# A change to a kernel

A Trainium2 kernel in Tile. Each change is traced through the code before it is run; then its result is given, and at the end why.

## The inputs

From the reference program:

~~~python
D_MODEL = 1024
BATCH = 1
SEQ = 512
DEPTH = 2
CTX_LEN = 256
GRID_W = 64
D_FF = 2816
N_MOD = 9
EPS = 1e-6
ROPE_BASE = 10000.0
Q_BLOCK = 128
MLA_HEADS = 8
MLA_NOPE = 64
MLA_ROPE = 32
MLA_V = 64
MLA_Q_LORA = 384
MLA_KV_LORA = 256
CONV_CH = 512
CONV_WIDTH = 31
HEAD_DIM = 64
GQA_HEADS = 8
GQA_KV_HEADS = 2
NA_HEADS = 8
WIN_H = 8
WIN_W = 16
EVEN_KV_COLS = MLA_KV_LORA + MLA_ROPE
EVEN_CONV_OFF = EVEN_KV_COLS + MLA_Q_LORA
EVEN_COLS = EVEN_CONV_OFF + 2 * CONV_CH
GQA_KV_W = GQA_KV_HEADS * HEAD_DIM
GQA_Q_W = GQA_HEADS * HEAD_DIM
NA_W = NA_HEADS * HEAD_DIM
ODD_KV_COLS = 2 * GQA_KV_W + 2 * NA_W
ODD_COLS = ODD_KV_COLS + GQA_Q_W + NA_W
MIX_OUT = MLA_HEADS * MLA_V + CONV_CH
kernel_name = "hybrid_conv_mla_gqa_natten_dit_block"
_drawn_inputs = setup_inputs
def setup_inputs(seed: int = 0) -> dict:
    key = jax.random.key(seed)
    k_x, k_c, k_ctx, k_cc, k_layers = jax.random.split(key, 5)
    inputs = {
        "x": jax.random.normal(k_x, (BATCH, SEQ, D_MODEL), jnp.float32),
        "c": jax.random.normal(k_c, (BATCH, D_MODEL), jnp.float32),
        "ctx": jax.random.normal(k_ctx, (BATCH, CTX_LEN, D_MODEL), jnp.float32),
        "c_ctx": jax.random.normal(k_cc, (D_MODEL,), jnp.float32),
    }
    layer_keys = jax.random.split(k_layers, DEPTH)
    for i in range(DEPTH):
        inputs.update(_layer_params(layer_keys[i], i))
    return inputs
def setup_inputs(seed=0):
    import zlib
    import numpy as np
    out = dict(_drawn_inputs(seed))
    spreads = {}
    factors = {'ctx': 3.265,
     'l0_mod_b': 3.49,
     'l0_ffn1_norm': 8.0,
     'l0_mix_norm': 8.0,
     'l0_mla_q_norm': 8.0,
     'l0_mla_w_uq': 3.418,
     'l0_mla_kv_norm': 8.0,
     'l0_mla_q_gain': 8.0,
     'l0_mla_k_gain': 8.0,
     'l0_conv_glu_b': 29.136,
     'l0_conv_dw_b': 30.141,
     'l0_conv_ln_g': 41.557,
     'l0_conv_ln_b': 38.529,
     'l0_ffn2_norm': 8.0,
     'l1_mod_b': 4.047,
     'l1_ffn1_norm': 8.0,
     'l1_mix_norm': 8.0,
     'l1_gqa_q_gain': 26.163,
     'l1_gqa_k_gain': 8.0,
     'l1_na_q_gain': 8.0,
     'l1_na_k_gain': 8.0,
     'l1_na_rpb': 57.869,
     'l1_ffn2_norm': 31.92}
    for name, (base, spread) in spreads.items():
        noise = np.random.default_rng([zlib.crc32(name.encode()), seed]).standard_normal(out[name].shape)
        drawn = base * np.exp(spread * noise) if base else spread * noise
        out[name] = __import__('jax').numpy.asarray(drawn.astype(out[name].dtype))
    for name, factor in factors.items():
        out[name] = (out[name] * factor).astype(out[name].dtype)
    return out
~~~

## The kernel

This version passes the check below. Parts that the changes do not touch are left out, as marked.

~~~python
from contextlib import ExitStack
import numpy as np
import concourse.bass as bass
import concourse.tile as tile
from concourse import mybir
F32 = mybir.dt.float32
F32R = mybir.dt.float32r
AF = mybir.ActivationFunctionType
ALU = mybir.AluOpType
AX = mybir.AxisListType
D = 1024
DFF = 2816
NF = DFF // 128
NL = 512
NC = 256
NT = NL + NC
EPS = 1e-6
CHUNKS = (8, 7, 7)
AREA = 1540
AREA_D = 1626
YW = NL + NC + 45
CW = NL + NC + 15
C1 = NL + 15
MLA_SCALE = 96.0 ** -0.5
HD_SCALE = 64.0 ** -0.5
NEG = -1.0e30
TAPS0 = 50
TAPT = (0, 1, 2, 3, 5)
_COLS = {}
# ... lines 30 to 44 left out
class Kern:
    def __init__(self, tc, es, ins, out, dbg=None):
# ... lines 47 to 49 left out
        self.I = ins
# ... lines 51 to 54 left out
        pool = lambda n, b, **k: es.enter_context(tc.tile_pool(name=n, bufs=b, **k))
        const = pool("const", 1)
        self.wr = pool("wr", 2)
        self.mr = pool("mr", 2)
        self.ws = pool("ws", 3)
        self.tmp = pool("tmp", 8)
        self.tmq = pool("tmq", 3)
        self.st = pool("st", 8)
# ... lines 63 to 65 left out
        self.pss = pool("pss", 2, space=bass.MemoryType.PSUM)
        nc = self.nc
        cols = _cols()
        self.small = const.tile([128, cols["_n"][0]], F32, name="small")
        nc.scalar.dma_start(self.small, ins["small"])
        self.sT = const.tile([128, 8, 32], F32, name="sT")
        nc.scalar.dma_start(self.sT, ins["cT"])
        self.sl = pool("sl", 1)
        self.rb = const.tile([128, NT], F32, name="rb")
        self.acc = const.tile([128, NT], F32, name="acc")
        self.mod = [const.tile([128, 72, 2], F32, name=f"mod{i}") for i in range(2)]
        self.am = const.tile([128, 8, 2], F32, name="am")
        self.hg = const.tile([128, 8, 2], F32, name="hg")
        self.ones = const.tile([128, 128], F32, name="ones")
        nc.vector.memset(self.ones, 1.0)
        self.epst = const.tile([128, 1], F32, name="epst")
        nc.vector.memset(self.epst, EPS)
        self.identr = const.tile([128, 128], F32R, name="identr")
        nc.vector.tensor_copy(self.identr, self.col("ident"))
        self.gcomb = const.tile([128, 1], F32, name="gcomb")
        self.nagq = const.tile([128, 64], F32, name="nagq")
        nc.scalar.activation(self.sT, self.sT, AF.Silu)
        self.evflip = 0
    def col(self, name):
        o, n = _cols()[name]
        return self.small[:, o:o + n]
    def nm(self, p):
        self.uid += 1
        return f"{p}{self.uid}"
    def area(self, tag):
        w = AREA_D if tag[0] == "D" else AREA
        return self.sl.tile([128, w], F32, name=self.nm(tag + "_"), tag=tag)
    def rows(self, tags, w, n=8, per=2):
        if isinstance(tags, str):
            tags = [tags + str(i) for i in range(4)]
        ts = [self.area(t) for t in tags[:(n + per - 1) // per]]
        return [ts[i // per][:, (i % per) * w:(i % per + 1) * w] for i in range(n)]
    def t768(self):
        return self.tmp.tile([128, CW + 1], F32, name=self.nm("t"), tag="t")[:, :NT]
    def stat(self, n):
        if n <= 8:
            return self.sts.tile([128, 8], F32, name=self.nm("sm"), tag="sm")[:, :n]
        return self.st.tile([128, 96], F32, name=self.nm("st"), tag="st")[:, :n]
    def pda(self):
        return self.psa.tile([128, 1024], F32, name=self.nm("pa"), tag="pa")
    def pdb(self):
        return self.psb.tile([128, 1024], F32, name=self.nm("pb"), tag="pb")
    def pd(self):
        self.pdn += 1
        return self.pdb() if self.pdn % 3 == 0 else self.pda()
    def p1(self):
        return self.pss.tile([128, 512], F32, name=self.nm("p1"), tag="p1")
    def mm(self, out, l, r, st, sp):
        self.nc.tensor.matmul(out, l.bitcast(F32R), r.bitcast(F32R), start=st, stop=sp)
    def mmf(self, out, l, r, st, sp):
        self.nc.tensor.matmul(out, l, r, start=st, stop=sp)
    def tt(self, o, a, b, op, e=None):
        (e or self.nc.vector).tensor_tensor(o, a, b, op=op)
    def stt(self, o, a, s, b, op0, op1):
        self.nc.vector.scalar_tensor_tensor(o, a, s, b, op0=op0, op1=op1)
    def raw(self, src, n):
        r = self.wr.tile([128, 1024], F32, name=self.nm("r"), tag="r")[:, :n]
        self.nc.sync.dma_start(r, src)
        return r
    def unit(self, src, n):
        r = self.raw(src, n)
        hi = self.ws.tile([128, 1024], F32R, name=self.nm("wh"), tag="wh")[:, :n]
        lo = self.ws.tile([128, 1024], F32R, name=self.nm("wl"), tag="wl")[:, :n]
        self.nc.scalar.copy(hi, r)
        self.tt(lo, r, hi.bitcast(F32), ALU.subtract)
        return hi, lo
    def pcopy(self, o, a, s=1.0):
        self.nc.gpsimd.tensor_scalar(o, a, s, 1.0, op0=ALU.mult, op1=ALU.mult)
    def evac(self, o, a):
        self.evflip ^= 1
        if self.evflip:
            self.nc.scalar.copy(o, a)
        else:
            self.nc.vector.tensor_copy(o, a)
    def split(self, hi, lo, src, he="act"):
        hr = hi.bitcast(F32R)
        if he == "act":
            self.nc.scalar.copy(hr, src)
        elif he == "pool":
            self.pcopy(hr, src)
        else:
            self.nc.vector.tensor_copy(hr, src)
        self.tt(lo.bitcast(F32R), src, hi, ALU.subtract)
# ... lines 154 to 187 left out
    def mod_unit(self, both=False):
# ... lines 189 to 193 left out
        if both and k % 2:
            u = self.wr.tile([128, 1024], F32, name=self.nm("r"), tag="r")
        else:
            u = self.mr.tile([128, 1024], F32, name=self.nm("m"), tag="m")
# ... lines 198 to 215 left out
    def bg(self, n=1):
        for _ in range(n):
            if self.mq:
                self.mod_unit()
    def finish_part(self):
        while self.mk:
            self.mod_unit()
    def need(self, L, m):
        while (L, m) in self.mq:
            self.mod_unit()
    def set_am(self, L, j, m):
        g = self.col(f"nrm{L}")[:, j * 8:(j + 1) * 8].unsqueeze(2).broadcast_to((128, 8, 2))
        self.stt(self.am, self.mod[L][:, m * 8:(m + 1) * 8, :], 1.0, g, ALU.add, ALU.mult)
    def segs(self, lat_only):
        return ((0, NL, 0),) if lat_only else ((0, NL, 0), (NL, NT, 1))
    def sq_acc(self, d, nt):
        x = self.xv[d][:, :nt]
        if d == 0:
            self.nc.scalar.activation(self.acc[:, :nt], x, AF.Square)
        else:
            t = self.t768()[:, :nt]
            self.nc.scalar.activation(t, x, AF.Square)
            self.tt(self.acc[:, :nt], self.acc[:, :nt], t, ALU.add, self.nc.gpsimd)
    def prep(self, d, lat_only):
        for a, b, v in self.segs(lat_only):
            s = self.am[:, d, v:v + 1]
            self.pcopy(self.xh[d][:, a:b].bitcast(F32R), self.xv[d][:, a:b], s)
            self.stt(self.xl[d][:, a:b].bitcast(F32R), self.xv[d][:, a:b], s, self.xh[d][:, a:b], ALU.mult, ALU.subtract)
    def prep_shift(self, L, m, lat_only):
        W = 514 if lat_only else 770
        self.xh = self.rows("B", W)
        self.xl = self.rows("C", W)
        sh = self.mod[L][:, m * 8:(m + 1) * 8, :]
        for d in range(8):
            sd = sh[:, d, 0:1].broadcast_to((128, 2)) if lat_only else sh[:, d, :]
            self.split(self.xh[d][:, W - 2:W], self.xl[d][:, W - 2:W], sd, "dve")
    def ffn(self, win, wout, lat_only, after=None, hooks=None):
# ... lines 253 to 259 left out
        for ci, n in enumerate(CHUNKS):
            hh = self.rows("D", nt, n)
            hl = self.rows("E", nt, n)
            for j in range(n):
# ... lines 264 to 282 left out
                if lat_only:
                    v2 = lambda p: p.rearrange("p (b n) -> p b n", b=2)[:, :, :256]
                    r2 = lambda p: p[:, :512].rearrange("p (b n) -> p b n", b=2)
                else:
                    v2 = lambda p: p[:, :768]
                    r2 = lambda p: p
                self.tt(r2(sg), v2(pg), r2(self.rb), ALU.mult)
                self.tt(r2(up), v2(pu), r2(self.rb), ALU.mult)
# ... lines 291 to 296 left out
            for d in range(8):
                sz = n * 128
                wh, wl = self.unit(wout[off:off + 128 * sz].rearrange("(p q) -> p q", p=128), sz)
                if not (ci == len(CHUNKS) - 1 and d > 5):
                    self.bg()
                off += 128 * sz
                p = self.pd()
                og = ((0, 512, 0),) if lat_only else ((0, 512, 0), (512, 768, 512))
                for k in range(n):
                    ks = slice(k * 128, (k + 1) * 128)
                    for i, (w, h) in enumerate(((wh, hh), (wh, hl), (wl, hh))):
                        for a, b, o in og:
                            self.mm(p[:, o:o + b - a], w[:, ks], h[k][:, a:b], k == 0 and i == 0, k == n - 1 and i == 2)
                for a, b, v in self.segs(lat_only):
                    self.stt(self.xv[d][:, a:b], p[:, a:b], self.hg[:, d, v:v + 1], self.xv[d][:, a:b], ALU.mult, ALU.add)
                if ci == len(CHUNKS) - 1 and after is not None:
                    after(d)
            if (ci, "end") in hooks:
                hooks[(ci, "end")]()
    def set_hg(self, L, m, f):
        self.nc.vector.tensor_scalar(self.hg, self.mod[L][:, m * 8:(m + 1) * 8, :], f, None, op0=ALU.mult)
    def mix_h(self, L, m):
        hh = self.rows("B", NT)
        hl = self.rows("C", NT)
        for d in range(8):
            t = self.t768()
            for a, b, v in self.segs(False):
                self.stt(t[:, a:b], self.xv[d][:, a:b], self.am[:, d, v:v + 1], self.rb[:, a:b], ALU.mult, ALU.mult)
            for a, b, v in self.segs(False):
                sh = self.mod[L][:, m * 8 + d, v:v + 1]
                self.nc.scalar.activation(hh[d][:, a:b].bitcast(F32R), t[:, a:b], AF.Identity, bias=sh)
                self.stt(hl[d][:, a:b].bitcast(F32R), t[:, a:b], sh, hh[d][:, a:b], ALU.add, ALU.subtract)
        self.hh, self.hl = hh, hl
    def sweep(self, src, off, N, kper, tiles):
# ... lines 331 to 334 left out
        while k < 8:
            kn = min(kper, 8 - k)
            wh, wl = self.unit(src[:, off + k * N:off + (k + kn) * N], kn * N)
            for kk in range(kn):
                ws = slice(kk * N, (kk + 1) * N)
                for i, t in enumerate(tiles):
                    ts = slice(t * 128, (t + 1) * 128)
                    for j, (h, w) in enumerate(((self.hh, wh), (self.hl, wh), (self.hh, wl))):
                        self.mm(pt[i], h[k + kk][:, ts], w[:, ws], k + kk == 0 and j == 0, k + kk == 7 and j == 2)
            k += kn
        return pt
    def up_tile(self, ps, hi, lo, t, ws, c0, N):
        n = len(ws)
        ts = slice(t * 128, (t + 1) * 128)
        for k in range(n):
            wh, wl = ws[k]
            for j, (h, w) in enumerate(((hi, wh), (lo, wh), (hi, wl))):
                self.mm(ps[:, :N], h[k][:, ts], w[:, c0:c0 + N], k == 0 and j == 0, k == n - 1 and j == 2)
    def pin(self, ins):
        self.tc.keep_in_program_order(ins)
    def flow(self, items):
        nc = self.nc
        pin = self.pin
        st = {}
        N = len(items)
        for i in range(N + 3):
            if i < N:
                S, n = items[i][:2]
                ps, bias = S()
            if 2 <= i < N + 2:
                P, _, m = st[i - 2]
                pt = self.pdb()
                for k in range(m // 128):
                    ks = slice(k * 128, (k + 1) * 128)
                    pin(nc.tensor.transpose(pt[:, ks], P[:, ks], self.col("ident")))
                PT = self.t768()
                pin(nc.scalar.copy(PT[:, :m], pt[:, :m]))
                st[i - 2] = PT
            if i < N:
                if bias is not None:
                    pin(nc.vector.tensor_tensor(ps[:, 0:256], ps[:, 0:256], bias, op=ALU.add))
                nm = self.stat(1)
                pin(nc.vector.tensor_reduce(nm, ps[:, :n], axis=AX.X, op=ALU.max, negate=True))
                P = self.t768()
                sm = self.stat(1)
                pin(nc.scalar.activation(P[:, :n], ps[:, :n], AF.Exp, bias=nm, accum_out=sm))
                st[i] = (P, sm, n)
            if 1 <= i < N + 1:
                P, sm, m = st[i - 1]
                ri = self.stat(1)
                pin(nc.vector.reciprocal(ri, sm))
                pin(nc.gpsimd.tensor_scalar(P[:, :m], P[:, :m], ri, 1.0, op0=ALU.mult, op1=ALU.mult))
            if i >= 3:
                items[i - 3][2](st.pop(i - 3))
            if i < N:
                for f in items[i][3]:
                    f()
    def pair_values(self, PT, second, col, v0, v1):
        if self.po is None:
            self.po = self.p1()
        self.PTs.append(PT)
        if not second:
            return
        n = len(v0)
        for kt in range(n):
            for i, v in enumerate((v0[kt], v1[kt])):
                self.pin(self.nc.tensor.matmul(self.po[i * 64:(i + 1) * 64, col:col + 128], v,
                                               self.PTs[i][:, kt * 128:(kt + 1) * 128], start=(kt == 0),
                                               stop=(kt == n - 1), tile_position=(0, i * 64)))
        self.PTs = []
    def put_heads(self, o, h, po, last):
        r = slice((h % 2) * 64, (h % 2) * 64 + 64)
        n = o.shape[-1] // 256
        ov = o.rearrange("p (a b n) -> p a b n", b=2, n=128)
        pv = po.rearrange("p (a n) -> p a n", a=n)
        self.pin(self.nc.vector.tensor_copy(ov[r, :, 0, :], pv[0:64]))
        self.pin(self.nc.vector.tensor_copy(ov[r, :, 1, :], pv[64:128]))
        if last:
            self.po = None
    def rope_tables(self, gname, cname, sname, n, h):
        T = self.t768()[:, :4 * n * h].rearrange("p (i t j) -> p i t j", i=4, t=n)
        g = self.col(gname)
        cs = self.col(cname).rearrange("p (t j) -> p t j", t=n)
        sn = self.col(sname).rearrange("p (t j) -> p t j", t=n)
        g1 = g[:, :h].unsqueeze(1).broadcast_to((128, n, h))
        g2 = g[:, h:2 * h].unsqueeze(1).broadcast_to((128, n, h))
        for i, (a, b) in enumerate(((g1, cs), (g2, sn), (g1, sn), (g2, cs))):
            self.tt(T[:, i, :, :], b, a, ALU.mult)
        return T
    def conv_unit(self, c):
        nc = self.nc
        pp = []
        for gu in range(2):
            wh, wl = self.unit(self.I["wconv"][c * 2 + gu], 1024)
            p = self.pd()
            pp.append(p)
            for k in range(8):
                ks = slice(k * 128, (k + 1) * 128)
                for i, (w, x) in enumerate(((wh, self.hh), (wh, self.hl), (wl, self.hh))):
                    for a, b in ((0, 512), (512, 768)):
                        self.mm(p[:, a:b], w[:, ks], x[k][:, a:b], k == 0 and i == 0, k == 7 and i == 2)
        sg = self.t768()
        gb = self.col("glub")
# ... lines 438 to 442 left out
    def conv_taps(self, c, lo, hi, pool, pin=lambda i: i):
        nc = self.nc
        y = self.yb[c]
        cv = self.cv[c]
        dw = self.col("dw")[:, c * 31:(c + 1) * 31]
        for w in range(lo, hi):
            yw = y[:, w:w + CW]
            if w == 0:
                nc.scalar.activation(cv, yw, AF.Identity, bias=self.col("dwb")[:, c:c + 1], scale=dw[:, 0:1])
            elif pool:
                t = self.tmp.tile([128, CW + 1], F32, name=self.nm("t"), tag="t")[:, :CW]
                nc.scalar.activation(t, yw, AF.Copy, scale=dw[:, w:w + 1])
                nc.gpsimd.tensor_tensor(cv, cv, t, op=ALU.add)
            else:
                pin(nc.vector.scalar_tensor_tensor(cv, yw, dw[:, w:w + 1], cv, op0=ALU.mult, op1=ALU.add))
    def conv_ln(self):
        nc = self.nc
# ... lines 460 to 473 left out
        hi = self.rows(["D0", "D1"], NT, 4)
        lo = self.rows(["E1", "E2"], NT, 4)
# ... lines 476 to 487 left out
    def even_mixer(self):
# ... lines 489 to 530 left out
        for nat, hi, lo, n, gn in ((natA, ckh, ckl, 2, "kvg"), (natB, cqh, cql, 3, "qg")):
            for k in range(n):
# ... lines 533 to 535 left out
                g = self.col(gn)[:, k:k + 1]
                nc.scalar.activation(hi[k].bitcast(F32R), p[:, :768], AF.Copy, scale=g)
                self.stt(lo[k].bitcast(F32R), p[:, :768], g, hi[k], ALU.mult, ALU.subtract)
        hv = lambda a: a.rearrange("p (h e) -> p h e", e=96)
        K = [hv(a) for a in self.rows("A", NT, 6)]
        V = self.rows("C", 512, 6, 3)
        wk = [self.unit(self.I["wukv"][k], 1024) for k in range(2)]
        h8 = lambda a: a.rearrange("p (h e) -> p h e", h=8)
        for t in range(6):
            p = self.pd()
            self.up_tile(p, ckh, ckl, t, wk, 0, 512)
            self.up_tile(p[:, 512:1024], ckh, ckl, t, wk, 512, 512)
            nc.vector.tensor_copy(K[t][:, :, 0:64], h8(p[:, 0:512]))
            nc.scalar.copy(V[t], p[:, 512:1024])
            sq = self.t768()
            nc.scalar.activation(sq[:, 0:512], p[:, 0:512], AF.Square)
            sK = self.stat(8)
            nc.vector.tensor_reduce(sK, h8(sq[:, 0:512]), axis=AX.X, op=ALU.add)
            rK = self.rstd(sK, 8, 1.0 / 64)
            self.tt(K[t][:, :, 0:64], K[t][:, :, 0:64], rK.unsqueeze(2).broadcast_to((128, 8, 64)), ALU.mult, nc.gpsimd)
        self.tt(kr, kr, v2(rA, 1).unsqueeze(2).broadcast_to((128, 6, 32)), ALU.mult)
        gk = self.col("gkr")
        self.tt(kr[:, 4:6, :], kr[:, 4:6, :], gk.unsqueeze(1).broadcast_to((128, 2, 32)), ALU.mult)
        T = self.rope_tables("gkr", "cosm", "sinm", 4, 16)
        tm = [self.t768()[:, 0:64].rearrange("p (t j) -> p t j", t=4) for _ in range(4)]
        x1, x2 = kr[:, 0:4, 0:16], kr[:, 0:4, 16:32]
        for i, x in enumerate((x1, x2, x1, x2)):
            self.tt(tm[i], x, T[:, i, :, :], ALU.mult)
        self.tt(x1, tm[0], tm[1], ALU.subtract)
        self.tt(x2, tm[2], tm[3], ALU.add)
        for t in range(6):
            self.evac(K[t][:, :, 64:96], kr[:, t, :].unsqueeze(1).broadcast_to((128, 8, 32)))
        Q = [hv(a) for a in self.rows(["E0", "E1", "C2"], NT, 6)]
        ws = [self.unit(self.I["wuq"][k], 768) for k in range(3)]
        T = self.rope_tables("gqr", "cosm", "sinm", 4, 16)
        gq = self.col("gqr")
        for t in range(6):
            p = self.pd()
            self.up_tile(p, cqh, cql, t, ws, 0, 512)
            self.up_tile(p[:, 512:768], cqh, cql, t, ws, 512, 256)
            nc.scalar.copy(Q[t][:, :, 0:64], h8(p[:, 0:512]))
            nc.scalar.copy(Q[t][:, :, 64:96], h8(p[:, 512:768]))
            sq = self.t768()
            nc.scalar.activation(sq, p[:, 0:768], AF.Square)
            sQ = self.stat(16)
            nc.vector.tensor_reduce(sQ[:, 0:8], h8(sq[:, 0:512]), axis=AX.X, op=ALU.add)
            nc.vector.tensor_reduce(sQ[:, 8:16], h8(sq[:, 512:768]), axis=AX.X, op=ALU.add)
            rQ = self.rstd(sQ, 16, [(lambda a: a[:, 0:8], 1.0 / 64), (lambda a: a[:, 8:16], 1.0 / 32)], MLA_SCALE)
            self.tt(Q[t][:, :, 0:64], Q[t][:, :, 0:64], rQ[:, 0:8].unsqueeze(2).broadcast_to((128, 8, 64)), ALU.mult, nc.gpsimd)
            self.tt(Q[t][:, :, 64:96], Q[t][:, :, 64:96], rQ[:, 8:16].unsqueeze(2).broadcast_to((128, 8, 32)), ALU.mult)
            if t >= 4:
                self.tt(Q[t][:, :, 64:96], Q[t][:, :, 64:96], gq.unsqueeze(1).broadcast_to((128, 8, 32)), ALU.mult)
                continue
            tm = [self.t768()[:, 0:128].rearrange("p (h j) -> p h j", h=8) for _ in range(4)]
            x1, x2 = Q[t][:, :, 64:80], Q[t][:, :, 80:96]
            for i, x in enumerate((x1, x2, x1, x2)):
                self.tt(tm[i], x, T[:, i, t, :].unsqueeze(1).broadcast_to((128, 8, 16)), ALU.mult, nc.gpsimd)
            self.tt(x1, tm[0], tm[1], ALU.subtract, nc.gpsimd)
            self.tt(x2, tm[2], tm[3], ALU.add, nc.gpsimd)
        taps = [(2, w) for w in range(31)] + [(3, w) for w in range(31)] + [(1, w) for w in range(14, 31)]
        n0 = TAPS0
# ... lines 597 to 599 left out
        O = self.rows(["B3", "C3"], NT, 4)
        bufs = [self.rows(t, NT, 4) for t in (["A3", "E3"], ["E2", "B0"], ["B1", "B2"])]
        def quarter(h, j):
            kth, ktl, qth, qtl = (b[0:96, :] for b in bufs[h % 3])
            p = self.p1()[0:96, 0:384]
            nat, hi, lo = (K, kth, ktl) if j < 2 else (Q, qth, qtl)
            t0 = (j % 2) * 3
            cs = slice(t0 * 128, t0 * 128 + 384)
            hi, lo = hi[:, cs], lo[:, cs]
            for t in range(3):
                self.pin(nc.tensor.transpose(p[:, t * 128:(t + 1) * 128], nat[t0 + t][:, h, :], self.col("ident")))
            g = self.gcomb[0:96, :] if j < 2 else self.ones[0:96, 0:1]
            self.pin(nc.scalar.activation(hi.bitcast(F32R), p, AF.Copy, scale=g))
            self.pin(nc.vector.scalar_tensor_tensor(lo.bitcast(F32R), p, g, hi, op0=ALU.mult, op1=ALU.subtract))
        def mk(h, t):
            gs, n = (((0, 512, 0), (512, 768, 512)), 768) if t < 4 else (((512, 768, 0),), 256)
            kt0, nk = (0, 6) if t < 4 else (4, 2)
            def S():
                kth, ktl, qth, qtl = (b[0:96, :] for b in bufs[h % 3])
                ts = slice(t * 128, (t + 1) * 128)
                s = self.pda()
                for j, (q, k) in enumerate(((qth, kth), (qtl, kth), (qth, ktl))):
                    for a, b, o in gs:
                        self.pin(nc.tensor.matmul(s[:, o:o + b - a], q[:, ts].bitcast(F32R), k[:, a:b].bitcast(F32R),
                                                  start=j == 0, stop=j == 2))
                return s, None
            def V_(PT):
                vs = [V[kt0 + kt][:, h * 64:(h + 1) * 64] for kt in range(nk)]
                self.pair_values(PT, t % 2, (t // 2) * 128, vs, vs)
                if t == 5:
                    self.put_heads(O[h // 2], h, self.po[:, 0:384], True)
            ex = []
            if 1 <= t <= 4 and h < 7:
                ex.append(lambda: quarter(h + 1, t - 1))
            def tap():
                if taps:
                    c, w = taps.pop(0)
                    self.conv_taps(c, w, w + 1, False, self.pin)
            if t in TAPT:
                ex.append(tap)
            return S, n, V_, ex
        for j in range(4):
            quarter(0, j)
        self.flow([mk(h, t) for h in range(8) for t in range(6)])
        for c, w in taps:
            self.conv_taps(c, w, w + 1, False)
        ch, cl = self.conv_ln()
        oh = self.rows(["D2", "D3"], NT, 4)
        ol = self.rows(["E0", "E3"], NT, 4)
        for j in range(4):
            self.split(oh[j], ol[j], O[j])
        return list(zip(oh, ol)) + list(zip(ch, cl))
    def rope_q(self, x, T, nh):
        tm = [self.t768()[:, 0:nh * 32].rearrange("p (h j) -> p h j", h=nh) for _ in range(4)]
        x1, x2 = x[:, :, 0:32], x[:, :, 32:64]
        e = (self.nc.vector, self.nc.gpsimd, self.nc.vector, self.nc.gpsimd)
        for i, y in enumerate((x1, x2, x1, x2)):
            self.tt(tm[i], y, T[i].unsqueeze(1).broadcast_to((128, nh, 32)), ALU.mult, e[i])
        self.tt(x1, tm[0], tm[1], ALU.subtract)
        self.tt(x2, tm[2], tm[3], ALU.add, self.nc.gpsimd)
    def head_stats(self, src, dst, sq, nh):
        self.nc.scalar.activation(sq[:, :nh * 64], src, AF.Square)
        self.nc.vector.tensor_reduce(dst, sq[:, :nh * 64].rearrange("p (h e) -> p h e", h=nh), axis=AX.X, op=ALU.add)
    def odd_mixer(self):
        nc = self.nc
        A0, A1, D2, D3, E2, E3 = (self.area(n) for n in ("A0", "A1", "D2", "D3", "E2", "E3"))
        h8 = lambda a: a.rearrange("p (h e) -> p h e", h=8)
        cq = [h8(A0[:, 512 * t:512 * (t + 1)]) for t in range(3)] + [h8(A1[:, 0:512])]
        ck = A1[:, 512:1280].rearrange("p (t h e) -> p t h e", t=6, h=2)
        nk = [h8(a) for a in self.rows(["A2", "A3"], 512, 6, 3)]
        nv = self.rows(["D0", "D1"], 512, 6, 3)
        nq = [h8(D2[:, 512 * t:512 * (t + 1)]) for t in range(3)] + [h8(D3[:, 0:512])]
        cv = D3[:, 512:1280].rearrange("p (t n) -> p t n", t=6)
        bias = self.rows(["E0", "E1"], 384, 8, 4)
        v64 = E2[:, 0:1536].rearrange("p (t n) -> p t n", t=3)
        mask = E3[:, 0:1024].rearrange("p (b y) -> p b y", b=4)
        nc.scalar.dma_start(mask, self.I["mask"].rearrange("p (b y) -> p b y", b=4))
        for h in range(8):
            nc.scalar.dma_start(bias[h], self.I["rpbT"][:, h * 384:(h + 1) * 384])
        W = self.I["wodd"]
        hv = lambda a, n: a.rearrange("p (h e) -> p h e", h=n)
        pt = self.sweep(W, 0, 512, 2, range(4))
        sq_ = self.stat(32)
        for t in range(4):
            nc.vector.tensor_copy(cq[t], hv(pt[t], 8))
            self.head_stats(pt[t], sq_[:, t * 8:(t + 1) * 8], self.t768(), 8)
        pt = self.sweep(W, 4096, 256, 4, range(6))
        sk_ = self.stat(12)
        for t in range(6):
            nc.vector.tensor_copy(ck[:, t], hv(pt[t][:, 0:128], 2))
            nc.scalar.copy(cv[:, t], pt[t][:, 128:256])
            self.head_stats(pt[t][:, 0:128], sk_[:, t * 2:(t + 1) * 2], self.t768(), 2)
        rq = self.rstd(sq_, 32, 1.0 / 64, HD_SCALE)
        rk = self.rstd(sk_, 12, 1.0 / 64)
        T = self.rope_tables("gqq", "cosh", "sinh", 4, 32)
        for t in range(4):
            self.tt(cq[t], cq[t], rq[:, t * 8:(t + 1) * 8].unsqueeze(2).broadcast_to((128, 8, 64)), ALU.mult)
            self.rope_q(cq[t], [T[:, i, t, :] for i in range(4)], 8)
        T = self.rope_tables("gqk", "cosh", "sinh", 4, 32)
        for t in range(6):
            self.tt(ck[:, t], ck[:, t], rk[:, t * 2:(t + 1) * 2].unsqueeze(2).broadcast_to((128, 2, 64)), ALU.mult)
            if t < 4:
                self.rope_q(ck[:, t], [T[:, i, t, :] for i in range(4)], 2)
            else:
                self.tt(ck[:, t], ck[:, t], self.col("gqk").unsqueeze(1).broadcast_to((128, 2, 64)), ALU.mult)
        pt = self.sweep(W, 6144, 512, 2, range(6))
        snk = self.stat(48)
        for t in range(6):
            nc.vector.tensor_copy(nk[t], hv(pt[t], 8))
            self.head_stats(pt[t], snk[:, t * 8:(t + 1) * 8], self.t768(), 8)
        pt = self.sweep(W, 10240, 512, 2, range(6))
# ... lines 711 to 715 left out
        pt = self.sweep(W, 14336, 512, 2, range(4))
        snq = self.stat(32)
        for t in range(4):
            nc.vector.tensor_copy(nq[t], hv(pt[t], 8))
            self.head_stats(pt[t], snq[:, t * 8:(t + 1) * 8], self.t768(), 8)
        kk4 = self.rows("B", NT, 4)
        KH, KL = kk4[0::2], kk4[1::2]
        C2 = self.area("C2")
        QT = self.rows("C", 512, 6, 3) + [C2[:, 0:512], C2[:, 512:1024]]
        for g in range(2):
# ... lines 726 to 728 left out
            for r in range(2):
                nc.scalar.copy(kdv[0][:, :, r, :].bitcast(F32R), src)
            for r in range(2):
                self.tt(kdv[1][:, :, r, :].bitcast(F32R), src, kdv[0][:, :, 0, :], ALU.subtract)
            for s, dst in ((0, KH[g]), (1, KL[g])):
                p = self.pd()
                for t in range(6):
                    nc.tensor.transpose(p[:, t * 128:(t + 1) * 128].bitcast(F32R), kd[s][:, t * 128:(t + 1) * 128].bitcast(F32R), self.identr)
                self.evac(dst.bitcast(F32R), p[:, :768])
        for hp in range(4):
            p = self.pd()
            for i in range(2):
                h = hp * 2 + i
                pk = self.t768()
                pv = pk[:, 0:512].rearrange("p (t s e) -> p t s e", t=4, s=2)
                for t in range(4):
                    self.split(pv[:, t, 0, :], pv[:, t, 1, :], cq[t][:, h, :], "pool")
                for t in range(4):
                    nc.tensor.transpose(p[:, i * 512 + t * 128:i * 512 + (t + 1) * 128].bitcast(F32R),
                                        pk[:, t * 128:(t + 1) * 128].bitcast(F32R), self.identr)
                self.evac(QT[h].bitcast(F32R), p[:, i * 512:(i + 1) * 512])
        rnk = self.rstd(snk, 48, 1.0 / 64)
        rnq = self.rstd(snq, 32, 1.0 / 64, HD_SCALE)
        self.tt(self.nagq, self.col("naq"), self.col("nak"), ALU.mult)
        for t in range(6):
            self.tt(nk[t], nk[t], rnk[:, t * 8:(t + 1) * 8].unsqueeze(2).broadcast_to((128, 8, 64)), ALU.mult, nc.gpsimd)
            if t < 4:
                self.tt(nq[t], nq[t], rnq[:, t * 8:(t + 1) * 8].unsqueeze(2).broadcast_to((128, 8, 64)), ALU.mult, nc.gpsimd)
                self.tt(nq[t], nq[t], self.nagq.unsqueeze(1).broadcast_to((128, 8, 64)), ALU.mult, nc.gpsimd)
        A0, A1, B2 = (self.area(n) for n in ("A0", "A1", "B2"))
        Og = [A0[:, 512 * j:512 * (j + 1)] for j in range(3)] + [A1[:, 0:512]]
        On = [B2[:, 512 * j:512 * (j + 1)] for j in range(3)] + [A1[:, 512:1024]]
        r5 = lambda a, o: a[:, o:o + 512]
        B3, C3 = self.area("B3"), self.area("C3")
        kqs = [(C3[:, 0:768], r5(B3, 0), r5(B3, 512)), (C3[:, 768:1536], r5(B3, 1024), r5(C2, 1024))]
        pk = {}
        def na_split(h):
            kp = self.mr.tile([128, 1024], F32, name=self.nm("m"), tag="m")
            qp = self.mr.tile([128, 1024], F32, name=self.nm("m"), tag="m")
            kv = kp[:, 0:768].rearrange("p (t s e) -> p t s e", t=6, s=2)
            qv = qp.rearrange("p (s t r e) -> p s t r e", s=2, t=4, r=2)
            for t in range(6):
                x = nk[t][:, h, :]
                self.pin(nc.gpsimd.tensor_scalar(kv[:, t, 0, :].bitcast(F32R), x, 1.0, 1.0, op0=ALU.mult, op1=ALU.mult))
                self.pin(nc.vector.tensor_tensor(kv[:, t, 1, :].bitcast(F32R), x, kv[:, t, 0, :], op=ALU.subtract))
            for t in range(4):
                x = nq[t][:, h, :].unsqueeze(1).broadcast_to((128, 2, 64))
                self.pin(nc.gpsimd.tensor_scalar(qv[:, 0, t].bitcast(F32R), x, 1.0, 1.0, op0=ALU.mult, op1=ALU.mult))
                self.pin(nc.vector.tensor_tensor(qv[:, 1, t].bitcast(F32R), x, qv[:, 0, t], op=ALU.subtract))
            pk[h] = (kp, qp)
        def na_quarter(h, j):
            kp, qp = pk[h]
            kb, q0, q1 = kqs[h % 2]
            p = self.p1()
            src, o, n, dst = ((kp, 0, 3, kb[:, 0:384]), (kp, 384, 3, kb[:, 384:768]), (qp, 0, 4, q0), (qp, 512, 4, q1))[j]
            for t in range(n):
                self.pin(nc.tensor.transpose(p[:, t * 128:(t + 1) * 128].bitcast(F32R),
                                             src[:, o + t * 128:o + (t + 1) * 128].bitcast(F32R), self.identr))
            if j % 2:
                self.pin(nc.scalar.copy(dst.bitcast(F32R), p[:, :n * 128]))
            else:
                self.pin(nc.vector.tensor_copy(dst.bitcast(F32R), p[:, :n * 128]))
        def mkg(h, t):
            g = h // 4
            def S():
                s = self.pda()
                q = QT[h][:, t * 128:(t + 1) * 128]
                for j, k in enumerate((KH[g], KL[g])):
                    for a, b in ((0, 512), (512, 768)):
                        self.pin(nc.tensor.matmul(s[:, a:b], q.bitcast(F32R), k[:, a:b].bitcast(F32R), start=j == 0, stop=j == 1))
                return s, None
            def V_(PT):
                vs = [cv[:, kt, g * 64:(g + 1) * 64] for kt in range(6)]
                self.pair_values(PT, t % 2, (t // 2) * 128, vs, vs)
                if t == 3:
                    self.put_heads(Og[h // 2], h, self.po[:, 0:256], False)
            ex = []
            if h < 7 and t == 0:
                ex.append(lambda: na_split(h + 1))
            return S, 768, V_, ex
        WS = (0, 64, 192, 256)
        def mkn(h, b):
            y0 = (16, 8, 8, 0)[b] * 8
            c = slice(h * 64, (h + 1) * 64)
            def values(ws):
                lat = [nv[ws // 128 + j] if ws % 128 == 0 else v64[:, ws // 128 + j, :] for j in range(2)]
                return [v[:, c] for v in lat + [nv[4], nv[5]]]
            def S():
                kb, q0, q1 = kqs[h % 2]
                tm = self.tmq.tile([128, 256], F32, name=self.nm("tm"), tag="tm")
                self.pin(nc.gpsimd.tensor_tensor(tm, bias[h][:, y0:y0 + 256], mask[:, b, :], op=ALU.add))
                s = self.pda()
                for a, o in ((WS[b], 0), (512, 256)):
                    for j in range(2):
                        self.pin(nc.tensor.matmul(s[:, o:o + 256], (q0, q1)[j][:, b * 128:(b + 1) * 128].bitcast(F32R),
                                                  kb[:, a:a + 256].bitcast(F32R), start=j == 0, stop=j == 1))
                return s, tm
            def V_(PT):
                self.pair_values(PT, b % 2, 256 + (b // 2) * 128, values(WS[b - b % 2]), values(WS[b - b % 2 + 1]))
                if b == 3:
                    self.put_heads(On[h // 2], h, self.po[:, 256:512], True)
            ex = []
            if h < 7:
                ex.append(lambda: na_quarter(h + 1, b))
            return S, 512, V_, ex
        na_split(0)
        for j in range(4):
            na_quarter(0, j)
        items = []
        for h in range(8):
            items += [mkg(h, 0), mkg(h, 1), mkn(h, 0), mkn(h, 1), mkg(h, 2), mkg(h, 3), mkn(h, 2), mkn(h, 3)]
        self.flow(items)
        oh = self.rows("D", 512, 8, 3)
        ol = self.rows("E", 512, 8, 3)
        for j in range(8):
            self.split(oh[j], ol[j], Og[j] if j < 4 else On[j - 4])
        return list(zip(oh, ol))
    def mix_out(self, wo, ops, L, lat_only, after):
        nc = self.nc
        nt = NL if lat_only else NT
        for d in range(8):
            nc.scalar.dma_start(self.xv[d][:, :nt], self.I["xs"][:, d, :nt])
        for d in range(8):
            wh, wl = self.unit(wo[d], 1024)
            p = self.pd()
            for k in range(8):
                ks = slice(k * 128, (k + 1) * 128)
                oh, ol = ops[k]
                for i, (w, h) in enumerate(((wh, oh), (wh, ol), (wl, oh))):
                    for a, b, v in self.segs(lat_only):
                        self.mm(p[:, a:b], w[:, ks], h[:, a:b], k == 0 and i == 0, k == 7 and i == 2)
            for a, b, v in self.segs(lat_only):
                self.stt(self.xv[d][:, a:b], p[:, a:b], self.mod[L][:, 40 + d, v:v + 1], self.xv[d][:, a:b], ALU.mult, ALU.add)
            after(d)
    def dump(self, name):
        if name in self.dbg:
            for d in range(8):
                self.nc.gpsimd.dma_start(self.dbg[name][:, d, :], self.xv[d])
    def build(self):
        nc = self.nc
        I = self.I
        self.mk = 0
        order = (1, 0, 2, 4, 3, 5, 7, 6, 8)
        self.mq = [(L, m) for L in range(2) for m in order]
        self.xv = self.rows("A", NT)
        for _ in range(8):
            self.mod_unit(True)
        for d in range(8):
            nc.sync.dma_start(self.xv[d], I["xT"][:, d, :])
        for _ in range(8):
# ... lines 879 to 886 left out
        for L in range(2):
            last = L == 1
            nt = NL if last else NT
            def gate(m):
                self.need(L, m)
                self.set_hg(L, m, 0.5)
            def spill(d):
                self.sq_acc(d, NT)
                nc.gpsimd.dma_start(I["xs"][:, d, :nt], self.xv[d][:, :nt])
            self.ffn(I[f"win{L}a"], I[f"wout{L}a"], False, spill, {(0, "mid"): lambda: gate(2)})
            self.dump(f"f1_{L}")
            self.finish_part()
# ... lines 899 to 902 left out
            self.mix_h(L, 3)
            ops = self.odd_mixer() if last else self.even_mixer()
            self.xv = self.rows("A", nt)
            self.need(L, 7)
            self.set_am(L, 2, 7)
            self.need(L, 6)
            self.prep_shift(L, 6, last)
            def after_mix(d):
                self.prep(d, last)
                self.sq_acc(d, nt)
# ... lines 913 to 915 left out
            def mid2():
                if not last:
                    self.need(1, 1)
                    self.set_am(1, 0, 1)
                    self.need(1, 0)
                    self.prep_shift(1, 0, False)
            def after2(d):
                if last:
                    nc.scalar.dma_start(self.out[:, d, :], self.xv[d])
                else:
                    self.prep(d, False)
                    self.sq_acc(d, NT)
# ... lines 928 to 931 left out
def _units(w):
    n = w.shape[1] // 128
    return np.ascontiguousarray(w.reshape(-1, 128, n, 128).transpose(2, 1, 0, 3).reshape(n, 128, -1))
def _win(w):
    w = w.reshape(8, 128, 2, NF, 128)
    return np.ascontiguousarray(w.transpose(3, 2, 1, 0, 4).reshape(NF * 2, 128, 1024))
def _wout(w):
    w = w.reshape(NF, 128, 8, 128)
    o, f0 = [], 0
    for n in CHUNKS:
        for d in range(8):
            o.append(w[f0:f0 + n, :, d].transpose(1, 0, 2).reshape(-1))
        f0 += n
    return np.concatenate(o)
def _rows(w):
    return np.ascontiguousarray(w.reshape(8, 128, -1).transpose(1, 0, 2).reshape(128, -1))
def _pp(v):
    return np.ascontiguousarray(v.reshape(-1, 128).T)
def _rope_perm(n):
    return np.concatenate([np.arange(0, n, 2), np.arange(1, n, 2)])
def _rope(dim):
    t = np.arange(NL)
    n = dim // 4
    inv = (np.float32(10000.0) ** (-np.arange(n, dtype=np.float32) / np.float32(n))).astype(np.float32)
    row = (t // 64).astype(np.float32)
    col = (t % 64).astype(np.float32)
    ang = np.concatenate([row[:, None] * inv, col[:, None] * inv], axis=-1).astype(np.float32)
    lay = lambda a: np.ascontiguousarray(_perm(a).reshape(4, 128, -1).transpose(1, 0, 2).reshape(128, -1).astype(np.float32))
    return lay(np.cos(ang)), lay(np.sin(ang))
def _perm(a):
    return a.reshape(8, 64, -1).transpose(1, 0, 2).reshape(NL, -1)
def _rpb_table(rpb):
    H = rpb.shape[0]
    T = np.zeros((128, H, 48, 8), rpb.dtype)
    pad = np.zeros((H, 15, 63), rpb.dtype)
    pad[:, :, 16:47] = rpb
    for c in range(16):
        for r in range(8):
            T[c * 8 + r] = pad[:, 7 - r:15 - r, 15 - c:63 - c].transpose(0, 2, 1)
    return T.reshape(128, -1)
def _mask():
    m = np.full((128, 4, 32, 8), NEG, np.float32)
    st = (0, 8, 24, 32)
    for b in range(4):
        for c in range(16):
            col = 16 * b + c
            s = min(max(col - 8, 0), 48) - st[b]
            m[c * 8:(c + 1) * 8, b, s:s + 16, :] = 0.0
    return m.reshape(128, -1)
# ... lines 981 to 992 left out
    def put(name, v):
        o, n = cols[name]
        small[:v.shape[0] if v.ndim == 2 else 128, o:o + n] = v
# ... lines 996 to 1052 left out
def build(nc, arrays, dbg=()):
    ins = {}
    for n, v in arrays.items():
        ins[n] = nc.dram_tensor("in_" + n, v.shape, mybir.dt.from_np(v.dtype), kind="ExternalInput").ap()
    out = nc.dram_tensor("out_0", (128, 8, NL), F32, kind="ExternalOutput").ap()
    ins["xs"] = nc.dram_tensor("xs", (128, 8, NT), F32).ap()
    dg = {n: nc.dram_tensor("dbg_" + n, (128, 8, NT), F32, kind="ExternalOutput").ap() for n in dbg}
    with tile.TileContext(nc) as tc:
        with ExitStack() as es:
            Kern(tc, es, ins, out, dg).build()
def kernel(**inputs):
    import concourse.bacc as bacc
    from concourse.bass_utils import run_bass_kernel_spmd
    arrays = layout(inputs)
    nc = bacc.Bacc("TRN2", target_bir_lowering=False, num_devices=1)
    build(nc, arrays)
    r = run_bass_kernel_spmd(nc, [{"in_" + n: v for n, v in arrays.items()}], core_ids=[0])
    o = r.results[0]["out_0"]
    o = o.transpose(2, 1, 0).reshape(64, 8, D).transpose(1, 0, 2).reshape(1, NL, D)
    return np.ascontiguousarray(o)
~~~

## The check

Each version is built for the chip and then run in the instruction-level simulator with its race detector on. The run must end, and the outputs must be finite and agree with the reference within bounds. A version can fail by a data race, a semaphore race, a deadlock, NaN or inf, wrong values, a read of memory that it has not written, or a refusal by the build. The simulator fills memory that was never written with NaN and refuses most reads of bytes that still belong to an earlier tile. Tile gives a tile its slot at its first write; tiles of one tag take their slots in the order in which the code first writes them, while other ready work may be reordered; a deadlock over slots is found when the kernel is built.

## Change 1, to the kernel above

~~~diff
--- before.py
+++ after.py
@@ -356,20 +356,26 @@
         nc = self.nc
         pin = self.pin
         st = {}
+        later = []
         N = len(items)
-        for i in range(N + 3):
+        for i in range(N + 4):
             if i < N:
                 S, n = items[i][:2]
                 ps, bias = S()
-            if 2 <= i < N + 2:
-                P, _, m = st[i - 2]
+            if 3 <= i < N + 3:
+                P, _, m = st[i - 3]
                 pt = self.pdb()
                 for k in range(m // 128):
                     ks = slice(k * 128, (k + 1) * 128)
                     pin(nc.tensor.transpose(pt[:, ks], P[:, ks], self.col("ident")))
                 PT = self.t768()
                 pin(nc.scalar.copy(PT[:, :m], pt[:, :m]))
-                st[i - 2] = PT
+                st[i - 3] = PT
+            if 2 <= i < N + 2:
+                P, sm, m = st[i - 2]
+                ri = self.stat(1)
+                pin(nc.vector.reciprocal(ri, sm))
+                pin(nc.gpsimd.tensor_scalar(P[:, :m], P[:, :m], ri, 1.0, op0=ALU.mult, op1=ALU.mult))
             if i < N:
                 if bias is not None:
                     pin(nc.vector.tensor_tensor(ps[:, 0:256], ps[:, 0:256], bias, op=ALU.add))
@@ -379,16 +385,13 @@
                 sm = self.stat(1)
                 pin(nc.scalar.activation(P[:, :n], ps[:, :n], AF.Exp, bias=nm, accum_out=sm))
                 st[i] = (P, sm, n)
-            if 1 <= i < N + 1:
-                P, sm, m = st[i - 1]
-                ri = self.stat(1)
-                pin(nc.vector.reciprocal(ri, sm))
-                pin(nc.gpsimd.tensor_scalar(P[:, :m], P[:, :m], ri, 1.0, op0=ALU.mult, op1=ALU.mult))
-            if i >= 3:
-                items[i - 3][2](st.pop(i - 3))
-            if i < N:
-                for f in items[i][3]:
-                    f()
+            if i >= 4:
+                items[i - 4][2](st.pop(i - 4))
+            for f in later:
+                f()
+            later = [r for r in [f() for f in (items[i][3] if i < N else [])] if r]
+        for f in later:
+            f()
     def pair_values(self, PT, second, col, v0, v1):
         if self.po is None:
             self.po = self.p1()
@@ -610,7 +613,7 @@
                 self.pin(nc.tensor.transpose(p[:, t * 128:(t + 1) * 128], nat[t0 + t][:, h, :], self.col("ident")))
             g = self.gcomb[0:96, :] if j < 2 else self.ones[0:96, 0:1]
             self.pin(nc.scalar.activation(hi.bitcast(F32R), p, AF.Copy, scale=g))
-            self.pin(nc.vector.scalar_tensor_tensor(lo.bitcast(F32R), p, g, hi, op0=ALU.mult, op1=ALU.subtract))
+            return lambda: self.pin(nc.vector.scalar_tensor_tensor(lo.bitcast(F32R), p, g, hi, op0=ALU.mult, op1=ALU.subtract))
         def mk(h, t):
             gs, n = (((0, 512, 0), (512, 768, 512)), 768) if t < 4 else (((512, 768, 0),), 256)
             kt0, nk = (0, 6) if t < 4 else (4, 2)
@@ -629,17 +632,17 @@
                 if t == 5:
                     self.put_heads(O[h // 2], h, self.po[:, 0:384], True)
             ex = []
-            if 1 <= t <= 4 and h < 7:
-                ex.append(lambda: quarter(h + 1, t - 1))
             def tap():
                 if taps:
                     c, w = taps.pop(0)
                     self.conv_taps(c, w, w + 1, False, self.pin)
             if t in TAPT:
                 ex.append(tap)
+            if 1 <= t <= 4 and h < 7:
+                ex.append(lambda: quarter(h + 1, t - 1))
             return S, n, V_, ex
         for j in range(4):
-            quarter(0, j)
+            quarter(0, j)()
         self.flow([mk(h, t) for h in range(8) for t in range(6)])
         for c, w in taps:
             self.conv_taps(c, w, w + 1, False)
@@ -666,7 +669,9 @@
         h8 = lambda a: a.rearrange("p (h e) -> p h e", h=8)
         cq = [h8(A0[:, 512 * t:512 * (t + 1)]) for t in range(3)] + [h8(A1[:, 0:512])]
         ck = A1[:, 512:1280].rearrange("p (t h e) -> p t h e", t=6, h=2)
-        nk = [h8(a) for a in self.rows(["A2", "A3"], 512, 6, 3)]
+        nkr = [self.area(n)[:, 0:1536] for n in ("A2", "A3")]
+        nk = [h8(a[:, 512 * t:512 * (t + 1)]) for a in nkr for t in range(3)]
+        nqr = [D2[:, 0:1536], D3[:, 0:512]]
         nv = self.rows(["D0", "D1"], 512, 6, 3)
         nq = [h8(D2[:, 512 * t:512 * (t + 1)]) for t in range(3)] + [h8(D3[:, 0:512])]
         cv = D3[:, 512:1280].rearrange("p (t n) -> p t n", t=6)
@@ -762,20 +767,26 @@
         B3, C3 = self.area("B3"), self.area("C3")
         kqs = [(C3[:, 0:768], r5(B3, 0), r5(B3, 512)), (C3[:, 768:1536], r5(B3, 1024), r5(C2, 1024))]
         pk = {}
-        def na_split(h):
-            kp = self.mr.tile([128, 1024], F32, name=self.nm("m"), tag="m")
-            qp = self.mr.tile([128, 1024], F32, name=self.nm("m"), tag="m")
-            kv = kp[:, 0:768].rearrange("p (t s e) -> p t s e", t=6, s=2)
-            qv = qp.rearrange("p (s t r e) -> p s t r e", s=2, t=4, r=2)
-            for t in range(6):
-                x = nk[t][:, h, :]
-                self.pin(nc.gpsimd.tensor_scalar(kv[:, t, 0, :].bitcast(F32R), x, 1.0, 1.0, op0=ALU.mult, op1=ALU.mult))
-                self.pin(nc.vector.tensor_tensor(kv[:, t, 1, :].bitcast(F32R), x, kv[:, t, 0, :], op=ALU.subtract))
-            for t in range(4):
-                x = nq[t][:, h, :].unsqueeze(1).broadcast_to((128, 2, 64))
-                self.pin(nc.gpsimd.tensor_scalar(qv[:, 0, t].bitcast(F32R), x, 1.0, 1.0, op0=ALU.mult, op1=ALU.mult))
-                self.pin(nc.vector.tensor_tensor(qv[:, 1, t].bitcast(F32R), x, qv[:, 0, t], op=ALU.subtract))
-            pk[h] = (kp, qp)
+        nkr = [a_.rearrange("p (t n) -> p t n", n=512) for a_ in nkr]
+        nqr = [a_.rearrange("p (t n) -> p t n", n=512) for a_ in nqr]
+        def na_split(h, j):
+            if j == 0:
+                pk[h] = [self.mr.tile([128, 1024], F32, name=self.nm("m"), tag="m") for _ in range(2)]
+            kp, qp = pk[h]
+            hs = slice(h * 64, (h + 1) * 64)
+            if j < 2:
+                kv = kp[:, j * 384:(j + 1) * 384].rearrange("p (t s e) -> p t s e", t=3, s=2)
+                x = nkr[j][:, :, hs]
+                hi, lo = kv[:, :, 0, :], kv[:, :, 1, :]
+            else:
+                j -= 2
+                x = nqr[j][:, :, hs]
+                qv = qp.rearrange("p (s t r e) -> p s t r e", s=2, t=4, r=2)
+                ts = (slice(0, 3), slice(3, 4))[j]
+                hi, lo = qv[:, 0, ts], qv[:, 1, ts]
+                x = x.unsqueeze(2).broadcast_to((128, x.shape[1], 2, 64))
+            self.pin(nc.gpsimd.tensor_scalar(hi.bitcast(F32R), x, 1.0, 1.0, op0=ALU.mult, op1=ALU.mult))
+            return lambda: self.pin(nc.vector.tensor_tensor(lo.bitcast(F32R), x, hi, op=ALU.subtract))
         def na_quarter(h, j):
             kp, qp = pk[h]
             kb, q0, q1 = kqs[h % 2]
@@ -784,10 +795,7 @@
             for t in range(n):
                 self.pin(nc.tensor.transpose(p[:, t * 128:(t + 1) * 128].bitcast(F32R),
                                              src[:, o + t * 128:o + (t + 1) * 128].bitcast(F32R), self.identr))
-            if j % 2:
-                self.pin(nc.scalar.copy(dst.bitcast(F32R), p[:, :n * 128]))
-            else:
-                self.pin(nc.vector.tensor_copy(dst.bitcast(F32R), p[:, :n * 128]))
+            return lambda: self.pin(nc.vector.tensor_copy(dst.bitcast(F32R), p[:, :n * 128]))
         def mkg(h, t):
             g = h // 4
             def S():
@@ -803,8 +811,8 @@
                 if t == 3:
                     self.put_heads(Og[h // 2], h, self.po[:, 0:256], False)
             ex = []
-            if h < 7 and t == 0:
-                ex.append(lambda: na_split(h + 1))
+            if h < 7:
+                ex.append(lambda: na_split(h + 1, t))
             return S, 768, V_, ex
         WS = (0, 64, 192, 256)
         def mkn(h, b):
@@ -828,12 +836,13 @@
                 if b == 3:
                     self.put_heads(On[h // 2], h, self.po[:, 256:512], True)
             ex = []
-            if h < 7:
-                ex.append(lambda: na_quarter(h + 1, b))
+            if h < 7 and b >= 2:
+                ex += [lambda: na_quarter(h + 1, 2 * b - 4), lambda: na_quarter(h + 1, 2 * b - 3)]
             return S, 512, V_, ex
-        na_split(0)
         for j in range(4):
-            na_quarter(0, j)
+            na_split(0, j)()
+        for j in range(4):
+            na_quarter(0, j)()
         items = []
         for h in range(8):
             items += [mkg(h, 0), mkg(h, 1), mkn(h, 0), mkn(h, 1), mkg(h, 2), mkg(h, 3), mkn(h, 2), mkn(h, 3)]
~~~

### Trace

1. Hunks, in diff order.
   - `flow`: the loop runs `N + 4` trips. Transposes move to item `i - 3`, normalisation to `i - 2`, values to `i - 4`. Callbacks returned by the item hooks are kept in `later` and run one trip afterwards. This touches tags "t" and "sm", `pda`, `pdb` and `p1`.
   - `quarter`: returns the `lo` subtraction as a lambda. This touches `p1` and `bufs`.
   - `mk`: the tap is put before the quarter. The prologue calls `quarter(0, j)()`.
   - `odd_mixer`: `nkr` and `nqr` are views of A2, A3, D2 and D3.
   - `na_split(h, j)`: four parts, each one Pool instruction plus a returned Vector instruction, on `mr` tag "m".
   - `na_quarter`: the copy out of PSUM is always Vector and is returned.
   - `mkg`: one split part per item. `mkn`: two quarters each in items b = 2 and b = 3. The prologue calls everything at once.

2. `flow` dataflow. Item 0 has scores and Exp at trip 0, `reciprocal` and Pool scaling at trip 2, transposes at trip 3 and values at trip 4. In each trip the transpose block precedes the normalisation block, and they touch different items (i - 3 and i - 2). At trip 3, `st[0]` is `(P, sm, m)` and becomes PT. At trip 4, `st.pop(0)` takes PT. The last item, N - 1, is transposed at trip N + 2 and consumed at N + 3, the last trip. The indices close.

3. Does tag "t" run out at 8 slots? At trip i the live P tiles are those of items i - 3 to i, four at most. PT(i - 3) is written at trip i. The first PT of a pair is held until its partner's `V_`, so it lives two trips, and at most three PTs are live. That gives seven. The even tap uses `pool=False`, so `conv_taps` takes no "t" tile from it. Seven fit in `pool("tmp", 8)`.

4. Tag "sm": `sm` of an item now lives two trips rather than one. With `nm` and `ri`, about five are live. The pool `sts` is created in left-out lines of `__init__`, so nothing is concluded from it.

5. Even `quarter`, tag "p1", `self.pss = pool("pss", 2, ...)`. The quarters of head h + 1 run at trips 6h + 1 to 6h + 4. Each tile now lives until the next trip's `for f in later`, which comes before the next quarter call, so only one quarter tile is live at a time. `po` for head h is first written when t = 1 is consumed, at trip 6h + 5, and is last read at trip 6h + 9 by `put_heads`. The next `po` is first written at 6h + 11. The live set is one `po` plus one quarter tile, which is two of two slots.
   The order on the queues also needs checking. At trip 6h + 2 the quarter's transposes need a slot, and the earlier quarter's `lo` precedes them in code. That `lo` depends only on earlier instructions, so this mixer closes.

6. Even `bufs[h % 3]`: quarter 3 of head h + 1 is called at trip 6h + 4 and its `lo` runs at 6h + 5. The first scores of head h + 1 are at 6h + 6. The buffer being overwritten belonged to head h - 2, whose scores are long finished. No stale or unwritten bytes arise.

7. Odd splits. `nkr[j]` becomes (128, 3, 512), and `[:, :, hs]` gives (128, 3, 64), matching `kv[:, :, 0, :]`. `nqr[1]` is (128, 1, 512), and after the broadcast (128, 1, 2, 64) matches `qv[:, 0, 3:4]`. The Pool instruction reads and writes SBUF only. Parts for head h + 1 run at trips 8h, 8h + 1, 8h + 4 and 8h + 5, with their `lo` halves at 8h + 1, 8h + 2, 8h + 5 and 8h + 6. Quarters 0 and 1 (kp) are at 8h + 6, and 2 and 3 (qp) at 8h + 7. Every byte transposed is written earlier in the code. The closures hold their own `hi`, `lo`, `x`, and the later `j -= 2` does not enter the lambda.

8. Odd `p1` tiles: do two quarters in one trip fit the two slots? The hook is
   `ex += [lambda: na_quarter(h + 1, 2 * b - 4), lambda: na_quarter(h + 1, 2 * b - 3)]`,
   and `later = [r for r in [f() for f in ...] if r]` runs both bodies before either returned copy. Take h = 0.
   - Trip 5 consumes item 1, the second of its pair. `pair_values` writes `po` with matmuls: slot 1 is taken. `po` is read by `put_heads` for item 5 at trip 9 and for item 7 at trip 11, and becomes None only at trip 11.
   - Trip 6 (item 6, b = 2): `na_quarter(1, 0)` transposes into its tile, taking slot 2. `na_quarter(1, 1)` then calls `self.p1()` and issues pinned transposes: a third live tile of tag "p1".
   - The third tile can get a slot only when `po` ends (trip 11) or quarter 0's tile ends. Quarter 0's tile ends with its Vector `tensor_copy`, issued at trip 7 by `for f in later`.

9. Can quarter 0's copy be scheduled ahead and free the slot? Its data is ready after quarter 0's transposes, so this depends on the pins. The copy is wrapped in `self.pin`, that is `keep_in_program_order`. Ahead of it among pinned Vector instructions at trip 7 stands
   `pin(nc.vector.tensor_reduce(nm, ps[:, :n], ...))`
   for item 7. That reduction reads `ps`, written by item 7's `S()`, whose matmuls are also pinned. On TensorE these follow quarter 1's pinned transposes of trip 6.
   So quarter 1's transpose waits for a slot; the slot waits for quarter 0's copy; the copy is held behind item 7's `tensor_reduce`; the reduction waits for item 7's score matmuls; and those are held behind quarter 1's transpose. The cycle holds even if pins apply only within one engine, and a global program order only tightens it.

10. Could `po` give way instead? Its end needs item 7's values at trip 11, which also follow the blocked transposes on TensorE. No other slot exists, since `pss` has 2 and all of these tiles share tag "p1". In the earlier code each quarter's copy was issued directly after its transposes, before another quarter began; the change removes that property. The prologue `na_quarter(0, j)()` copies at once and is sound. The trouble recurs at trip 7 with quarters 2 and 3.

11. Remaining places. `mr` tag "m" has 2 slots: head h + 1's pair is first written at trip 8h, after head h's last quarter transposes at 8h - 1, so it closes. `kqs[(h + 1) % 2]` is filled by trip 8h + 8, and the first `mkn` scores of head h + 1 are at 8h + 10. Vector reading PSUM and writing SBUF in the copies is legal.

12. Weighing: the data movement, shapes and indices hold. The one fault is certain, because three live "p1" tiles meet two slots and pinned order closes the circle. It arises in the odd mixer's first head, and slot cycles are found when the kernel is built, before any value is computed. The forecast is a deadlock over PSUM slots.

Verdict before the run: it deadlocks (chance of passing: 4 in 100).

### Result

The version deadlocked.

~~~text
DeadlockException: Deadlock detected!
Tile A2_2863_20681 (needed by I-20712, InstDMACopy from kernel.py::859) is waiting for a slot of tag 'A2' of pool 'sl' (bufs=1); all of that tag's slots are held by A2_2142_17410.
Tile A3_2864_20682 (needed by I-20714, InstDMACopy from kernel.py::859) is waiting for a slot of tag 'A3' of pool 'sl' (bufs=1); all of that tag's slots are held by A3_2143_17411.
Tile wh2888_20827 (needed by I-20829, InstTensorCopy from kernel.py::134) is waiting for a slot of tag 'wh' of pool 'ws' (bufs=3); all of that tag's slots are held by wh2874_20718, wh2878_20753, wh2883_20790.
Tile r2897_20899 (needed by I-20900, InstDMACopy from kernel.py::128) is waiting for a slot of tag 'r' of pool 'wr' (bufs=2); all of that tag's slots are held by r2887_20825, r2892_20862.
Tile B0_2865_20684 (needed by I-20692, InstTensorCopy from kernel.py::152) is waiting for a slot of tag 'B0' of pool 'sl' (bufs=1); all of that tag's slots are held by B0_2281_18395.
Tile B1_2866_20685 (needed by I-20696, InstTensorCopy from kernel.py::152) is waiting for a slot of tag 'B1' of pool 'sl' (bufs=1); all of that tag's slots are held by B1_2282_18396.
Tile B3_2868_20687 (needed by I-20704, InstTensorCopy from kernel.py::152) is waiting for a slot of tag 'B3' of pool 'sl' (bufs=1); all of that tag's slots are held by B3_2317_18599.
Tile p12373_18786 (needed by I-18787, InstMatmult from kernel.py::796) is waiting for a slot of tag 'p1' of pool 'pss' (bufs=2); all of that tag's slots are held by p12356_18722, p12372_18782.
If the tiles on a line above must be live at the same time, raise bufs= for their tag or give some of them another tag.
  line 1077, in kernel: build(nc, arrays)
  line 1069, in build: with tile.TileContext(nc) as tc:
~~~

## Trying a fix

Steps 8 and 9 found it: p12373_18786, needed by the transpose I-18787, is quarter 1's tile; p12356_18722 is po and p12372_18782 quarter 0's. One quarter per mkn item lets each deferred copy precede the next quarter's transposes; the other lines wait behind this cycle.

~~~diff
--- before.py
+++ after.py
@@ -837,6 +837,6 @@
                     self.put_heads(On[h // 2], h, self.po[:, 256:512], True)
             ex = []
-            if h < 7 and b >= 2:
-                ex += [lambda: na_quarter(h + 1, 2 * b - 4), lambda: na_quarter(h + 1, 2 * b - 3)]
+            if h < 7:
+                ex.append(lambda: na_quarter(h + 1, b))
             return S, 512, V_, ex
         for j in range(4):
~~~

Quarters now run at trips 8h + 2, 8h + 3, 8h + 6 and 8h + 7, each copied one trip later before the next quarter: one po and one quarter tile fill two slots. The kp halves end at trips 8h + 1 and 8h + 2, the qp halves by 8h + 6, so transposes read written bytes. The target kqs buffer last served scores at 8h - 1. A hidden fault in the wider split operands remains the main risk, and a small one. Chance of passing: 90 in 100.

The patched version passed the check.

The pass confirms that one quarter per `mkn` item removes the slot cycle, and that the wider split operands, the risk the forecast named, are accepted; the patched version was not run on a chip. The patch cures the fault. It gives up the pairing of quarters in the items b = 2 and b = 3, so their placement is the original one; the four-part splits and deferred copies stay. No hunk was tested alone.

## Why change 1 failed

The rule that decides the case is that a pool tile is given its slot at its first write and keeps it until its last use, so a deferred last read that cannot run ahead of the first write of another tile of its tag needs a slot for that tile that does not depend on the read. It comes from how Tile gives out slots and from the two slots of `pss`. Before the change each `na_quarter` issued its copy directly after its transposes, so a quarter's tile needed nothing from a later item in order to end.

On a chip. The build stops while the instructions are being ordered, so no program exists and nothing reaches a chip.

The trace in hindsight. The forecast was right, and steps 8 and 9 decided it: the count of "p1" tiles and the circle through the pinned order both hold. Step 4 left "sm" open because `sts` is created in left-out lines; the message lists no wait on "sm", "t" or "m", and the patched version's pass settles that these tags suffice with the same delays in `flow`. The recurrence at trip 7 in step 10 was not run, since the build stopped first.

To carry over. When a change delays the instruction that frees a pool tile by a loop trip, count the tiles of that tag that are live together up to the delayed instruction, long-lived ones such as `po` included, and follow the pinned order from the waiting write back to the freeing read.
